# A change to a kernel

A Trainium2 kernel in Tile. Each change is traced through the code before it is run; then its result is given, and at the end why.

## The inputs

From the reference program:

~~~python
D_MODEL = 1024
BATCH = 1
SEQ = 1024
DEPTH = 1
CHUNK = 64
D_MIX = D_MODEL
D_HGRN = D_MIX // 2
D_CONV = D_MIX - D_HGRN
HGRN_HEAD_DIM = 128
HGRN_HEADS = D_HGRN // HGRN_HEAD_DIM
CONV_WIDTH = 3
CONV_GROUPS = 8
EPS = 1e-6
IN_COLS = 4 * D_HGRN + 4 * D_CONV
kernel_name = "hgrn2_shortconv_parallel_hybrid"
_drawn_inputs = setup_inputs
def setup_inputs(seed: int = 0) -> dict:
    key = jax.random.key(seed)
    ks = jax.random.split(key, 9)
    f32 = jnp.float32
    x = jax.random.normal(ks[0], (BATCH, SEQ, D_MODEL), f32)
    norm_gain = 1.0 + 0.02 * jax.random.normal(ks[1], (DEPTH, D_MODEL), f32)
    w_in = jax.random.normal(ks[2], (DEPTH, D_MODEL, IN_COLS), f32) * D_MODEL ** -0.5
    lb_logits = 1.0 + 0.1 * jax.random.normal(ks[3], (DEPTH + 1, D_HGRN), f32)
    conv_w = jax.random.normal(ks[4], (DEPTH, CONV_WIDTH, D_CONV), f32) * CONV_WIDTH ** -0.5
    hgrn_norm_gain = 1.0 + 0.02 * jax.random.normal(ks[5], (DEPTH, D_HGRN), f32)
    conv_norm_gain = 1.0 + 0.02 * jax.random.normal(ks[6], (DEPTH, D_CONV), f32)
    w_out = jax.random.normal(ks[7], (DEPTH, D_MIX, D_MODEL), f32) * D_MIX ** -0.5
    final_norm_gain = 1.0 + 0.02 * jax.random.normal(ks[8], (D_MODEL,), f32)
    return {"x": x, "norm_gain": norm_gain, "w_in": w_in, "lb_logits": lb_logits,
            "conv_w": conv_w, "hgrn_norm_gain": hgrn_norm_gain,
            "conv_norm_gain": conv_norm_gain, "w_out": w_out,
            "final_norm_gain": final_norm_gain}
def setup_inputs(seed=0):
    import zlib
    import numpy as np
    out = dict(_drawn_inputs(seed))
    spreads = {}
    factors = {}
    for name, (base, spread) in spreads.items():
        noise = np.random.default_rng([zlib.crc32(name.encode()), seed]).standard_normal(out[name].shape)
        drawn = base * np.exp(spread * noise) if base else spread * noise
        out[name] = __import__('jax').numpy.asarray(drawn.astype(out[name].dtype))
    for name, factor in factors.items():
        out[name] = (out[name] * factor).astype(out[name].dtype)
    return out
~~~

## The kernel

This version passes the check below.

~~~python
import heapq
from contextlib import ExitStack
import concourse.bass as bass
import concourse.tile as tile
from concourse import mybir
from concourse.masks import make_identity
from concourse._compat import with_exitstack
F32 = mybir.dt.float32
F32R = mybir.dt.float32r
I32 = mybir.dt.int32
AF = mybir.ActivationFunctionType
ALU = mybir.AluOpType
PSUM = bass.MemoryType.PSUM
P = 128
D = 1024
S = 1024
NK = D // P
NT = S // P
W = 512
NH = 4
CH = 64
EPS = 1e-6
NWARM = 8
STEP = 16
SPACE = 7
LEAD = 5
NHL = 6
C_NG, C_HLB, C_CW, C_CG, C_HG = 0, 8, 16, 28, 32
NCOL = 36
A11, A12, A22, S1, S2, S3, S4 = range(7)
OPERAND = {"M1": (A11, "B11"), "M2": (A12, "B21"), "M3": (S4, "B22"), "M4": (A22, "T4"), "M5": (S1, "T1"),
           "M6": (S2, "T2"), "M7": (S3, "T3")}
ORDER = ["M1", "M5", "M2", "M6", "M3", "M4", "M7"]
NPLAIN = 2
PLAIN = ["P5", "P6", "P7", "P8", "P1", "P2", "P3", "P4"]
OPERAND.update({"P1": (A11, "B11"), "P2": (A12, "B21"), "P3": (A11, "B12"), "P4": (A12, "B22"), "P5": (S3, "B11"),
                "P6": (S4, "B21"), "P7": (S3, "B12"), "P8": (S4, "B22")})
class Stream:
    def __init__(self, nc):
        self.T, self.n, self.heap, self.work, self.seq, self.last = nc.tensor, 0, [], [], 0, 0
    def mm(self, *args, **kw):
        self.T.matmul(*args, **kw)
        self.n += 1
        self.due()
        if self.heap and self.heap[0][0] <= self.n and self.n >= self.last + SPACE:
            self.last = self.n
            heapq.heappop(self.heap)[2]()
            self.due()
    def due(self):
        while self.work and self.work[0][0] <= self.n:
            heapq.heappop(self.work)[2]()
    def later(self, delay, fn):
        heapq.heappush(self.heap, (self.n + delay, self.seq, fn))
        self.seq += 1
    def at(self, delay, *fns):
        for fn in fns:
            heapq.heappush(self.work, (self.n + delay, self.seq, fn))
            self.seq += 1
    def flush(self):
        while self.heap or self.work:
            q = min((q for q in (self.work, self.heap) if q), key=lambda q: q[0][0])
            self.n = max(self.n, q[0][0])
            heapq.heappop(q)[2]()
@with_exitstack
def hybrid_block(ctx: ExitStack, tc: tile.TileContext, xT, x, wv, wpair, wout, cols, fgain, out):
    nc = tc.nc
    A, V, G, T = nc.scalar, nc.vector, nc.gpsimd, nc.tensor
    const = ctx.enter_context(tc.tile_pool(name="const", bufs=1))
    hip = ctx.enter_context(tc.tile_pool(name="hip", bufs=NHL))
    lop = ctx.enter_context(tc.tile_pool(name="lop", bufs=NHL))
    rawp = ctx.enter_context(tc.tile_pool(name="rawp", bufs=6))
    tmp = ctx.enter_context(tc.tile_pool(name="tmp", bufs=8))
    qk = ctx.enter_context(tc.tile_pool(name="qk", bufs=2))
    sm = ctx.enter_context(tc.tile_pool(name="sm", bufs=2))
    dram = ctx.enter_context(tc.tile_pool(name="dram", bufs=2, space=bass.MemoryType.DRAM))
    psa = ctx.enter_context(tc.tile_pool(name="psa", bufs=1, space=PSUM))
    psb = ctx.enter_context(tc.tile_pool(name="psb", bufs=2, space=PSUM))
    pst = ctx.enter_context(tc.tile_pool(name="pst", bufs=2, space=PSUM))
    ctx.enter_context(tc.manual_schedule(engines={mybir.EngineType.PE, mybir.EngineType.SP, mybir.EngineType.Activation, mybir.EngineType.DVE, mybir.EngineType.Pool}))
    pe = Stream(nc)
    BUFS = {"tmp": 8, "keep": 3, "cn": 3}
    def t512(name, tag="tmp"):
        return tmp.tile([P, W], F32, tag=tag, name=name, bufs=BUFS[tag])
    def bank_a(i, name):
        return psa.tile([P, W], F32, tag=f"ps{i}", name=name)
    def f32(ap):
        return ap.bitcast(F32)
    XH = const.tile([P, 7, 4, W], F32R, name="XH")
    XL = const.tile([P, 7, 4, W], F32R, name="XL")
    rst = const.tile([P, NT], F32, name="rst")
    vo = const.tile([P, NT, W], F32, name="vo")
    mb = const.tile([P, 4, S], F32, name="mb")
    col = const.tile([P, NCOL], F32, name="col")
    epsc = const.tile([P, 1], F32, name="epsc")
    ones = const.tile([P, 1], F32, name="ones")
    zeros = const.tile([P, 1], F32, name="zeros")
    ident = const.tile([P, P], F32, name="ident")
    pa = [bank_a(t, f"pv{t}") for t in range(4)]
    V.memset(zeros, 0.0)
    V.memset(epsc, EPS)
    V.memset(ones, 1.0)
    mhalf = const.tile([P, NT], F32, name="mhalf")
    V.memset(mhalf, -0.5)
    for _ in range(NWARM):
        T.matmul(pa[3][:, :P], zeros.to_broadcast([P, P]), zeros.to_broadcast([P, P]), start=True, stop=True)
    make_identity(nc, ident)
    x0 = {}
    def x_at(hf, k):
        return x0[k] if hf == 0 else mb[:, k % 4, (k // 4) * W:(k // 4 + 1) * W]
    def v_parts(hf, k):
        b = ((S2, S1), (S3, S4))[hf][k // 4]
        return XH[:, b, k % 4, :], XL[:, b, k % 4, :]
    wvs = {}
    def split(hi, lo, src):
        A.copy(hi, src)
        V.tensor_tensor(lo, src, f32(hi), op=ALU.subtract)
    def load_wv(k):
        if k < 4:
            hi, lo = XH[:, A22, k, :], XL[:, A22, k, :]
        else:
            hi = hip.tile([P, W], F32R, tag="hi", name=f"wvh{k}")
            lo = lop.tile([P, W], F32R, tag="lo", name=f"wvl{k}")
        raw = rawp.tile([P, W], F32, tag="raw", name=f"wv{k}")
        nc.sync.dma_start(raw, wv[k])
        split(hi, lo, raw)
        wvs[k] = hi, lo
    V_ORDER = [range(NK), [4, 5, 6, 7, 0, 1, 2, 3]]
    def load_x(hf, k):
        if hf == 0:
            x0[k] = t512(f"x0_{k}")
        at = x_at(hf, k)
        hi, lo = v_parts(hf, k)
        g = col[:, C_NG + k:C_NG + k + 1]
        nc.sync.dma_start(at, xT[k, :, hf * W:(hf + 1) * W])
        if hf == 0 and k == 0:
            nc.sync.dma_start(col, cols)
        A.activation(hi, at, AF.Copy, scale=g)
        V.scalar_tensor_tensor(lo, at, g, f32(hi), op0=ALU.mult, op1=ALU.subtract)
    ssx = const.tile([P, 2, 4], F32, name="ssx")
    ssy = const.tile([P, 4], F32, name="ssy")
    def row_sum(t):
        xr = vo[:, 2 * t:2 * t + 2, :]
        nc.sync.dma_start(xr, x[t * P:(t + 1) * P, :].rearrange("p (a c) -> p a c", c=W))
        A.activation(xr, xr, AF.Square, accum_out=ssx[:, 0, t:t + 1])
    def half_row_sum(i):
        t, a = divmod(i, 2)
        xr = t512(f"xr{i}", "keep" if i < 3 else "cn") if i < 6 else qk.tile([P, W], F32, tag="kh", name=f"xr{i}")
        nc.sync.dma_start(xr, x[(4 + t) * P:(5 + t) * P, a * W:(a + 1) * W])
        A.activation(xr, xr, AF.Square, accum_out=(ssy if a else ssx[:, 1])[:, t:t + 1])
    def rsqrt(ap):
        G.tensor_tensor(ap, ap, mhalf[:, :ap.shape[1]], op=ALU.pow)
    def stats(hf):
        r = rst[:, 4 * hf:4 * hf + 4]
        if hf == 1:
            V.tensor_tensor(ssx[:, 1], ssx[:, 1], ssy, op=ALU.add)
        A.activation(r, ssx[:, hf], AF.Identity, bias=epsc, scale=1.0 / D)
        rsqrt(r)
    prs = {}
    def spread(hf):
        prs[hf] = pst.tile([P, W], F32, tag="t", name=f"pr{hf}")
        for t in range(4):
            T.transpose(prs[hf][:, t * P:(t + 1) * P], rst[:, 4 * hf + t:4 * hf + t + 1].to_broadcast([P, P]), ident)
    def normalise(hf, k):
        at = x_at(hf, k)
        V.scalar_tensor_tensor(at, at, col[:, C_NG + k:C_NG + k + 1], prs[hf], op0=ALU.mult, op1=ALU.mult)
    def split_a(b, k, fn=split):
        fn(XH[:, b, k, :], XL[:, b, k, :], x_at(*{A11: (0, k), A12: (0, k + 4), A22: (1, k + 4)}[b]))
    SUMS = {S3: ((0, 0), (0, 0), (1, 0), ALU.subtract), S1: ((1, 0), (1, 0), (1, 4), ALU.add),
            S2: ((1, 4), (1, 4), (0, 0), ALU.subtract), S4: ((0, 4), (0, 4), (1, 4), ALU.subtract)}
    def x_sum(which, k, eng):
        (h0, k0), (h1, k1), (h2, k2), op = SUMS[which]
        eng.tensor_tensor(x_at(h0, k + k0), x_at(h1, k + k1), x_at(h2, k + k2), op=op)
    def split_sum(which, k):
        h0, k0 = SUMS[which][0]
        split(XH[:, which, k, :], XL[:, which, k, :], x_at(h0, k + k0))
    def v_mms(hf, tiles, k):
        xh, xl = v_parts(hf, k)
        wh, wl = wvs[k]
        for t, p_ in enumerate(tiles):
            c = slice(t * P, (t + 1) * P)
            pe.mm(p_, xh[:, c], wh, start=(k == V_ORDER[hf][0]), stop=False)
            pe.mm(p_, xh[:, c], wl, start=False, stop=False)
            pe.mm(p_, xl[:, c], wh, start=False, stop=(k == V_ORDER[hf][-1]))
    def v_out(hf, t, p_):
        A.activation(vo[:, 4 * hf + t, :], p_, AF.Copy, scale=rst[:, 4 * hf + t:4 * hf + t + 1])
    mask = const.tile([P, P], F32, name="mask")
    G.memset(mask, 1.0)
    G.affine_select(out=mask, in_=mask, pattern=[[1, P]], compare_op=ALU.is_ge, fill=0.0, base=0,
                    channel_multiplier=-1)
    bones = const.tile([P, 2], F32, name="bones")
    G.memset(bones, 0.0)
    G.memset(bones[0:64, 0:1], 1.0 / 64)
    G.memset(bones[64:128, 1:2], 1.0 / 64)
    NS = 3
    scbuf = [const.tile([P, P], F32, name=f"sc{i}") for i in range(NS)]
    for s_ in scbuf:
        G.memset(s_, 0.0)
    pe.later(7 * 12 + 6, lambda: spread(0))
    for k in range(NK):
        load_wv(k)
        load_x(0, k)
        if 2 <= k < 6:
            row_sum(k - 2)
        if k == 6:
            stats(0)
        if k == NK - 1:
            load_x(1, V_ORDER[1][0])
            load_x(1, V_ORDER[1][1])
            half_row_sum(0)
            half_row_sum(1)
        v_mms(0, pa, k)
    lbt = const.tile([P, 4, NH], F32, name="lbt")
    l0, l1 = col[:, C_HLB:C_HLB + NH], col[:, C_HLB + NH:C_HLB + 2 * NH]
    V.tensor_tensor(lbt[:, 0], l0, l1, op=ALU.max)
    V.tensor_tensor(lbt[:, 1], l0, lbt[:, 0], op=ALU.subtract)
    V.tensor_tensor(lbt[:, 2], l1, lbt[:, 0], op=ALU.subtract)
    ex = const.tile([P, 2, NH], F32, name="ex")
    A.activation(ex, lbt[:, 1:3], AF.Exp)
    V.tensor_tensor(lbt[:, 3], ex[:, 0], ex[:, 1], op=ALU.add)
    V.reciprocal(lbt[:, 3], lbt[:, 3])
    lb = const.tile([P, NH], F32, name="lb")
    V.tensor_tensor(lb, ex[:, 0], lbt[:, 3], op=ALU.mult)
    oml = const.tile([P, NH], F32, name="oml")
    V.tensor_scalar(oml, lb, -1.0, 1.0, op0=ALU.mult, op1=ALU.add)
    npair = wpair.shape[0]
    products = [(n, m) for n in range(npair) for m in (PLAIN if n < NPLAIN else ORDER)]
    raws, sums, ops = {}, {}, {}
    prepared = {(0, name) for name in ("B11", "B21", "B12", "B22")}
    def fetch(n, *names):
        for name in names:
            raws.setdefault(n, {})[name] = rawp.tile([P, W], F32, tag="raw", name=f"{name}_{n}")
            nc.sync.dma_start(raws[n][name], wpair[n, ("B11", "B12", "B22", "B21").index(name)])
    def t_sum(n, name):
        b = raws[n]
        x, y = {"T1": ("B12", "B11"), "T2": ("B22", "T1"), "T3": ("B22", "B12"), "T4": ("B21", "T2")}[name]
        sums[n, name] = pst.tile([P, W], F32, tag="t", name=f"{name}_{n}")
        V.tensor_tensor(sums[n, name], b[x], b[y] if y in b else sums[n, y], op=ALU.subtract)
    def split_w(g):
        n, step = products[g]
        name = OPERAND[step][1]
        src = raws[n][name] if name in raws[n] else sums[n, name]
        hi = hip.tile([P, W], F32R, tag="hi", name=f"h{name}_{n}")
        lo = lop.tile([P, W], F32R, tag="lo", name=f"l{name}_{n}")
        A.copy(hi, src)
        pe.at(5, lambda: V.tensor_tensor(lo, src, f32(hi), op=ALU.subtract))
        ops[n, name] = hi, lo
    def prepare(g):
        if g >= len(products):
            return
        n, step = products[g]
        name = OPERAND[step][1]
        if (n, name) in prepared:
            return
        prepared.add((n, name))
        if name[0] == "T" and (n, name) not in sums:
            if name == "T4" and (n, "T2") not in sums:
                t_sum(n, "T2")
            t_sum(n, name)
        pe.at(14 if name[0] == "T" else 6, lambda: split_w(g))
        if n + 1 < npair and step in ("M6", "M7"):
            some = {"M6": ("B11", "B12", "B21"), "M7": ("B22",)}[step]
            pe.at(4, lambda: fetch(n + 1, *[b for b in some if b not in raws.get(n + 1, {})]))
    def product(ps, a, w, first, last=True, resumed=False):
        wh_, wl_ = w
        more = {} if not resumed else {"skip_group_check": True}
        for k in range(4):
            c = slice(k * P, (k + 1) * P)
            pe.mm(ps, wh_[:, c], XH[:, a, k, :], start=(first and k == 0), stop=False, **more)
            pe.mm(ps, wh_[:, c], XL[:, a, k, :], start=False, stop=False, **more)
            pe.mm(ps, wl_[:, c], XH[:, a, k, :], start=False, stop=(last and k == 3), **more)
    def bank_b(name):
        return psb.tile([P, W], F32, tag="ps", name=name)
    where = {}
    order = [2, 3, 0, 1]
    for n in range(NPLAIN, npair):
        where[n] = dict(zip("bdae", order))
        order = [order[2], order[1], order[3], order[0]]
    banks, kept = {}, {}
    def keep(name, n, ps):
        kept[n, name] = t512(f"{name}_{n}", "keep")
        A.copy(kept[n, name], ps)
    def run(g, handlers):
        n, step = products[g]
        c11, c12, c22, c21 = handlers
        if n < NPLAIN:
            i = int(step[1])
            if i % 2:
                banks[n, "p"] = bank_a({1: 0, 3: 1, 5: 2, 7: 3}[i], f"p{i}_{n}")
            ps = banks[n, "p"]
            prepare(g + LEAD)
            product(ps, OPERAND[step][0], ops[n, OPERAND[step][1]], i % 2 == 1, i % 2 == 0)
            if i % 2 == 0:
                {2: c11, 4: c12, 6: c21, 8: c22}[i](ps, None if i < 5 else rs1)
            return
        key = {"M1": "b", "M2": "a", "M3": "d", "M4": "e", "M5": "d", "M6": "b", "M7": "b"}[step]
        first = step in ("M1", "M2", "M4", "M5")
        if first:
            i = where[n][key]
            banks[n, key] = bank_a(i, f"p{key}_{n}")
        ps = banks[n, key]
        prepare(g + LEAD)
        product(ps, OPERAND[step][0], ops.pop((n, OPERAND[step][1])), first, resumed=not first)
        if step in ("M1", "M4", "M5", "M6"):
            keep({"M1": "m1", "M4": "m4", "M5": "m5", "M6": "u2"}[step], n, ps)
        elif step == "M2":
            c11(ps, kept.pop((n, "m1")))
        elif step == "M3":
            c12(ps, kept.pop((n, "u2")))
        else:
            c22(ps, kept.pop((n, "m5")))
            c21(ps, kept.pop((n, "m4")))
    def add(out_, ps, t):
        if t is None:
            A.copy(out_, ps)
        else:
            V.tensor_tensor(out_, ps, t, op=ALU.mult if t is rs1 else ALU.add)
    def head(h):
        gates = [None, None]
        gts = sm.tile([P, NT, 2], F32, tag="gt", name=f"gt{h}")
        qhs, khs = [None, None], {}
        lbc, omc = lb[:, h:h + 1], oml[:, h:h + 1]
        def forget(hf):
            lag = (24, 128)[hf] if h == 0 else 0
            def on(ps, t):
                nm = f"{h}_{hf}"
                if not (h == 0 and khs):
                    for i in (0, 1) if h == 0 else (hf,):
                        khs[i] = qk.tile([P, W], F32, tag="kh", name=f"kh{h}_{i}")
                f = khs[hf]
                add(f, ps, t)
                pe.at(lag + 4, lambda: A.activation(f, f, AF.Sigmoid),
                      lambda: A.activation(f, f, AF.Identity, scale=omc, bias=lbc))
                pe.at(lag + 20, lambda: decays(f, nm))
            def decays(kh, nm):
                e = t512(f"e{nm}")
                ev = e.rearrange("p (a b c) -> p a b c", b=2, c=CH)
                khv = kh.rearrange("p (a b c) -> p a b c", b=2, c=CH)
                gt = gts[:, 4 * hf:4 * hf + 4]
                gates[hf] = kh, e
                def scan(c0):
                    V.tensor_tensor_scan(e[:, c0:c0 + CH], kh[:, c0:c0 + CH], zeros.to_broadcast([P, CH]), 1.0,
                                         op0=ALU.mult, op1=ALU.add)
                for i in range(8):
                    pe.at(i, lambda i=i: scan(i * CH))
                pe.at(16, lambda: A.copy(gt, ev[:, :, :, CH - 1]),
                      lambda: A.activation(kh, kh, AF.Identity, scale=-1.0, bias=ones))
                def inverse():
                    ei = t512(f"ei{nm}")
                    eis.append(ei)
                    eis.append(ei.rearrange("p (a b c) -> p a b c", b=2, c=CH))
                eis = []
                gap = (5, 9)[hf]
                pe.at(9, inverse)
                for i in range(4):
                    pe.at(9 + gap * i, lambda c0=i * P: V.reciprocal(eis[0][:, c0:c0 + P], e[:, c0:c0 + P]))
                pe.at(10 + 4 * gap - 3, lambda: G.tensor_tensor(kh, kh, eis[0], op=ALU.mult),
                      lambda: G.tensor_tensor(ev[:, :, 0, :], ev[:, :, 0, :],
                                              eis[1][:, :, 0, CH - 1:CH].to_broadcast([P, 4, CH]), op=ALU.mult),
                      lambda: G.tensor_tensor(khv[:, :, 0, :], khv[:, :, 0, :],
                                              gt[:, :, 0:1].to_broadcast([P, 4, CH]), op=ALU.mult))
            return on
        def query(hf):
            lag = (62, 182)[hf] if h == 0 else (38, 78)[hf]
            def on(ps, t):
                if qhs[hf] is None:
                    for i in (0, 1) if h == 0 else (hf,):
                        qhs[i] = qk.tile([P, W], F32, tag="qh", name=f"qh{h}_{i}")
                add(qhs[hf], ps, t)
                pe.at(lag, lambda: V.tensor_tensor(qhs[hf], qhs[hf], gates[hf][1], op=ALU.mult))
            return on
        gg = sm.tile([P, NT - 1], F32, tag="gg", name=f"gg{h}")
        kts, states, decayed = {}, {}, {}
        def scores(pr):
            hf, a = divmod(pr, 4)
            n_ = f"{h}_{pr}"
            kp, qp = gates[hf][0][:, a * P:(a + 1) * P], qhs[hf][:, a * P:(a + 1) * P]
            psc = psb.tile([P, 2, P], F32, tag="ps", name=f"psc{n_}")
            T.matmul(psc[:, 0], kp, qp, start=True, stop=True)
            T.transpose(psc[:, 1], kp, ident)
            kts[pr] = sm.tile([P, P], F32, tag="kt", name=f"kt{n_}", bufs=3)
            pe.at(2, lambda: A.copy(kts[pr], psc[:, 1]),
                  lambda: V.copy_predicated(scbuf[(h * NT + pr) % NS], mask.bitcast(I32), psc[:, 0]))
        def combine(pr):
            hf, a = divmod(pr, 4)
            n_ = f"{h}_{pr}"
            qp = qhs[hf][:, a * P:(a + 1) * P]
            vp = vo[:, pr, h * P:(h + 1) * P]
            sc, state = scbuf[(h * NT + pr) % NS], states.get(pr)
            po = psb.tile([P, 2, P], F32, tag="ps", name=f"po{n_}")
            if pr < NT - 1:
                T.matmul(po[:, 1], kts[pr], vp, start=True, stop=True)
            if state is not None:
                T.matmul(po[:, 0], qp, state, start=True, stop=False)
            T.matmul(po[:, 0], sc, vp, start=(state is None), stop=True)
            def after():
                if pr == 0:
                    V.tensor_tensor(gg[:, 0:3], gts[:, 0:3, 1], gts[:, 1:4, 0], op=ALU.mult)
                if pr == 2:
                    V.tensor_tensor(gg[:, 3:], gts[:, 3:NT - 1, 1], gts[:, 4:NT, 0], op=ALU.mult)
                if pr < NT - 1:
                    st = sm.tile([P, P], F32, tag="state", name=f"st{n_}")
                    g = gg[:, pr:pr + 1]
                    if state is None:
                        V.tensor_scalar(st, po[:, 1], g, None, op0=ALU.mult)
                    else:
                        V.scalar_tensor_tensor(st, po[:, 1], g, decayed[pr], op0=ALU.mult, op1=ALU.add)
                    states[pr + 1] = st
                A.copy(vp, po[:, 0])
                A.activation(po[:, 0], po[:, 0], AF.Square, accum_out=ssa[:, h, pr:pr + 1])
            def decay():
                decayed[pr + 1] = sm.tile([P, P], F32, tag="dec", name=f"dec{n_}")
                A.activation(decayed[pr + 1], states[pr + 1], AF.Copy, scale=gg[:, pr + 1:pr + 2])
            pe.at(2, after)
            if pr < NT - 1:
                if pr < NT - 2:
                    pe.at(6, decay)
                    pe.later(STEP // 2, lambda: scores(pr + 2))
                pe.later(STEP, lambda: combine(pr + 1))
            else:
                pe.at(8, lambda: head_norm(h))
        def start():
            pe.later(0, lambda: scores(0))
            pe.later(8, lambda: scores(1))
            pe.later(STEP + 4, lambda: combine(0))
        return (forget(0), query(0), query(1), forget(1)), start
    ssa = const.tile([P, NH, NT], F32, name="ssa")
    def head_norm(h):
        s = ssa[:, h, :]
        A.activation(s, s, AF.Identity, bias=epsc, scale=1.0 / P)
        pe.at(3, lambda: rsqrt(s))
        def scale(hf):
            ov = vo[:, 4 * hf:4 * hf + 4, h * P:(h + 1) * P]
            G.tensor_tensor(ov, ov, s[:, 4 * hf:4 * hf + 4].unsqueeze(2).to_broadcast([P, 4, P]), op=ALU.mult)
        pe.at(8, lambda: scale(0))
        pe.at(16, lambda: scale(1))
    def conv_y(j, hf):
        return mb[:, j, hf * W:(hf + 1) * W]
    def conv_in(j):
        cw = [col[:, C_CW + 3 * j + i:C_CW + 3 * j + i + 1] for i in range(3)]
        us = [None, None]
        cs = [None, None]
        def tap(hf, i):
            y, cu = conv_y(j, hf), us[hf]
            V.scalar_tensor_tensor(y[:, i:], cu[:, :W - i], cw[2 - i], y[:, i:], op0=ALU.mult, op1=ALU.add)
            if hf == 1:
                V.scalar_tensor_tensor(y[:, :i], us[0][:, W - i:], cw[2 - i], y[:, :i], op0=ALU.mult, op1=ALU.add)
        def mult(hf):
            V.tensor_tensor(us[hf], us[hf], cs[hf], op=ALU.mult)
        def conv(hf):
            A.activation(conv_y(j, hf), us[hf], AF.Copy, scale=cw[2])
            pe.at(7, lambda: tap(hf, 1))
            pe.at(13, lambda: tap(hf, 2))
        def on_u(hf):
            def on(ps, t):
                us[hf] = t512(f"us{j}_{hf}", "tmp" if j else "cn")
                add(us[hf], ps, t)
                if hf == 1 and j:
                    pe.at(3, lambda: mult(1))
                    pe.at(7, lambda: conv(1))
            return on
        def on_c(hf):
            def on(ps, t):
                cs[hf] = t512(f"c{j}_{hf}", "tmp" if j else "keep")
                add(cs[hf], ps, t)
                if hf == 0 or j == 0:
                    pe.at(3, lambda: mult(hf))
                if hf == 0:
                    pe.at(7 if j else 90, lambda: conv(0))
                    if j == 0:
                        pe.at(100, lambda: conv(1))
            return on
        return on_u(0), on_c(0), on_c(1), on_u(1)
    def conv_out(j):
        cg = col[:, C_CG + j:C_CG + j + 1]
        def norm(hf, sq):
            nm = f"{j}_{hf}"
            pss = psb.tile([P, 2, 4], F32, tag="ps", name=f"pss{nm}")
            for t in range(4):
                T.matmul(pss[:, :, t], sq[:, t * P:(t + 1) * P], bones, start=True, stop=True)
            r2 = sm.tile([P, 2, 4], F32, tag="r2", name=f"r2{nm}")
            pe.at(3, lambda: A.activation(r2, pss, AF.Identity, bias=epsc, scale=1.0))
            pe.at(10, lambda: rsqrt(r2.rearrange("p g t -> p (g t)")))
            def to_rows():
                prr = psb.tile([2 * 4, P], F32, tag="ps", name=f"prr{nm}")
                T.transpose(prr, r2.rearrange("p g t -> p (g t)"), ident)
                rr = sm.tile([2 * 4, P], F32, tag="rr", name=f"rr{nm}", bufs=1)
                pe.at(2, lambda: A.copy(rr, prr))
                pe.at(9, lambda: store(rr))
            def store(rr):
                rows = dram.tile([2 * 4, P], F32, tag="rows", name=f"rows{nm}")
                nc.sync.dma_start(rows, rr)
                pe.at(22, lambda: load(rows))
            def load(rows):
                rs2 = t512(f"rs2{nm}", "cn")
                for g in range(2):
                    nc.sync.dma_start(rs2[g * 64:(g + 1) * 64, :],
                                      rows[g * 4:(g + 1) * 4].rearrange("t p -> (t p)").partition_broadcast(64))
                pe.at(28, lambda: scale(rs2))
            def scale(rs2):
                y = conv_y(j, hf)
                V.scalar_tensor_tensor(y, y, cg, rs2, op0=ALU.mult, op1=ALU.mult)
            pe.later(28, to_rows)
        def on_b(hf):
            def on(ps, t):
                y = conv_y(j, hf)
                b = t512(f"b{j}_{hf}", "cn")
                add(b, ps, t)
                pe.at(4, lambda: V.tensor_tensor(y, y, b, op=ALU.mult))
                pe.at(14, lambda: A.activation(b, y, AF.Square))
                pe.later(60 if j == 0 else 44, lambda: norm(hf, b))
            return on
        def on_z(hf):
            def on(ps, t):
                y = conv_y(j, hf)
                z, sg = t512(f"z{j}_{hf}"), t512(f"sg{j}_{hf}")
                add(z, ps, t)
                pe.at(9, lambda: A.activation(sg, z, AF.Sigmoid))
                pe.at(14, lambda: G.tensor_tensor(z, z, sg, op=ALU.mult))
                pe.at(20, lambda: G.tensor_tensor(y, y, z, op=ALU.mult))
            return on
        return on_b(0), on_z(0), on_z(1), on_b(1)
    place = {4: (A11, 0), 5: (A11, 2), 6: (A12, 0), 7: (A12, 2), 0: (S2, 0), 1: (S2, 2), 2: (S1, 0), 3: (S1, 2)}
    def mixed(part, k, hf):
        b, u = place[k]
        return part[:, b, u + hf, :]
    def put(k, hf, src):
        hi = mixed(XH, k, hf)
        A.copy(hi, src)
        pe.at(4, lambda: V.tensor_tensor(mixed(XL, k, hf), src, f32(hi), op=ALU.subtract))
    gated = {}
    def gate_a(i):
        def on(j, hf):
            def on_(ps, t):
                z = t512(f"za{j}_{hf}")
                sg = qk.tile([P, W], F32, tag="kh", name=f"sga{j}_{hf}")
                add(z, ps, t)
                pe.at(4, lambda: A.activation(sg, z, AF.Sigmoid))
                pe.at(10, lambda: G.tensor_tensor(z, z, sg, op=ALU.mult))
                gated[j, hf] = z
                def channels():
                    pt = bank_b(f"pt{j}_{hf}")
                    for t_ in range(4):
                        T.transpose(pt[:, t_ * P:(t_ + 1) * P], vo[:, 4 * hf + t_, j * P:(j + 1) * P], ident)
                    pe.at(3, lambda: V.scalar_tensor_tensor(z, pt, col[:, C_HG + j:C_HG + j + 1], z, op0=ALU.mult,
                                                            op1=ALU.mult))
                pe.later(28 if i == 0 else 38, channels)
            return on_
        return on(2 * i, 0), on(2 * i + 1, 0), on(2 * i + 1, 1), on(2 * i, 1)
    tiles = [bank_b("pv4"), bank_b("pv5"), bank_a(0, "pv6"), bank_a(1, "pv7")]
    rs1 = t512("rs1", "keep")
    pe.later(62, lambda: spread(1))
    pe.at(66, lambda: A.copy(rs1, prs[1]))
    first = ("B11", "B21", "B12", "B22")
    L = lambda k: lambda: load_x(1, k)
    N = lambda hf, *ks: [lambda k=k: normalise(hf, k) for k in ks]
    B = lambda b, *ks: [lambda k=k: split_a(b, k) for k in ks]
    X = lambda s, *ks: [lambda k=k: x_sum(s, k, V) for k in ks]
    XS = lambda s, *ks: [lambda k=k: split_sum(s, k) for k in ks]
    O = lambda hf, *ts: [lambda t=t: v_out(hf, t, (pa, tiles)[hf][t]) for t in ts]
    H = lambda *js: [lambda i=i: half_row_sum(i) for i in js]
    SW = lambda g: [lambda: split_w(g)]
    work = {
        0: O(0, 0, 1) + N(0, 0) + [L(6)] + O(0, 2) + N(0, 1) + O(0, 3) + H(2, 3) + N(0, 2),
        1: [L(7)] + N(0, 3, 4) + H(4, 5) + N(0, 5) + B(A11, 0),
        2: [L(0), lambda: fetch(0, *first)] + H(6, 7) + N(0, 6, 7) + B(A11, 1),
        3: [L(1)] + B(A11, 2, 3) + [lambda: stats(1)] + B(A12, 0),
        4: [L(2)] + SW(0) + B(A12, 1, 2),
        5: [L(3)] + SW(1) + B(A12, 3),
        6: N(1, 0, 4) + SW(2),
        7: N(1, 1, 5) + SW(3),
        8: O(1, 0, 1) + N(1, 2, 6) + [lambda: fetch(1, *first)] + O(1, 2, 3),
        9: N(1, 3, 7),
        10: X(S3, 0, 1),
        11: X(S3, 2, 3),
        12: X(S1, 0, 1) + B(A22, 0),
        13: X(S1, 2, 3) + B(A22, 1),
        14: B(A22, 2, 3) + XS(S1, 0),
        15: XS(S1, 1, 2),
        16: XS(S1, 3) + X(S2, 0),
        17: X(S2, 1, 2, 3) + [lambda: fetch(2, "B11", "B12", "B22", "B21")],
        18: XS(S2, 0, 1) + X(S4, 0),
        19: XS(S2, 2, 3) + X(S4, 1),
        20: XS(S3, 0, 1) + X(S4, 2),
        21: XS(S3, 2, 3) + X(S4, 3),
        22: XS(S4, 0, 1),
        23: XS(S4, 2),
        24: XS(S4, 3),
    }
    for i, todo in work.items():
        for j, fn in enumerate(todo):
            pe.at(12 * i + j * 10 // len(todo), fn)
    for k in V_ORDER[1]:
        v_mms(1, tiles, k)
    wo = {}
    OUT_ORDER = [4, 5, 6, 7, 0, 1, 2, 3]
    def load_out(n, k):
        i = OUT_ORDER.index(k)
        if n == 1:
            hi, lo = [part[:, (S3, A22)[i // 4], i % 4, :] for part in (XH, XL)]
        elif i >= NHL:
            hi, lo = [part[:, S4, i - NHL, :] for part in (XH, XL)]
        else:
            hi = hip.tile([P, W], F32R, tag="hi", name=f"woh{k}")
            lo = lop.tile([P, W], F32R, tag="lo", name=f"wol{k}")
        raw = rawp.tile([P, W], F32, tag="raw", name=f"wo{n}_{k}")
        nc.sync.dma_start(raw, wout[n, k])
        wo[n, k] = hi, lo
        def go():
            A.copy(hi, raw)
            pe.at(3, lambda: V.tensor_tensor(lo, raw, f32(hi), op=ALU.subtract))
        return go
    tasks = []
    for h in range(NH):
        tasks += [(conv_in(h), None), head(h), (conv_out(h), None)]
    tasks += [(gate_a(0), None), (gate_a(1), None)]
    for g, (n, step) in enumerate(products):
        if n == npair - 1:
            i = ORDER.index(step)
            if i == 1:
                for k in (4, 5):
                    put(k, 0, conv_y(k - 4, 0))
            if i == 3:
                put(6, 0, conv_y(2, 0))
            if i == 5:
                put(7, 0, conv_y(3, 0))
            if i == 4:
                for k in (0, 1):
                    pe.at(4 + 4 * k, lambda k=k: put(k, 0, gated[k, 0]))
            if i == 6:
                pe.at(10, lambda: pe.at(10, lambda: put(2, 0, gated[2, 0])))
            for k in {2: [0], 3: [1], 4: [2], 5: [3, 6], 6: [4, 7]}.get(i, ()):
                pe.at(16, load_out(0, OUT_ORDER[k]))
        run(g, tasks[n][0])
        if step == "M7" and n % 3 == 1 and n < 3 * NH:
            pe.at(62, tasks[n][1])
        if n == 1 and step == "P4":
            pe.at(108, tasks[1][1])
    ssr = const.tile([P, 2, NT], F32, name="ssr")
    rf = const.tile([P, NT], F32, name="rf")
    groups = [[0, 1]] + [[t] for t in range(2, NT)]
    jobs = [(0, g) for g in groups] + [(1, [t]) for t in range(NT)]
    xres, r0, r1 = {}, {}, {}
    ssl = const.tile([P, 1], F32, name="ssl")
    def out_mms(ps, slots, n, ks, c0=0, c1=W):
        for k in ks:
            hi, lo = wo[n, k]
            wh, wl = hi[:, c0:c1], lo[:, c0:c1]
            for p_, t in zip(ps, slots):
                p_ = p_[:, c0:c1]
                c = slice(t % 4 * P, (t % 4 + 1) * P)
                xh, xl = mixed(XH, k, t // 4)[:, c], mixed(XL, k, t // 4)[:, c]
                pe.mm(p_, xh, wh, start=(k == OUT_ORDER[0]), stop=False)
                pe.mm(p_, xh, wl, start=False, stop=False)
                pe.mm(p_, xl, wh, start=False, stop=(k == OUT_ORDER[-1]))
    def residual(i):
        if i < len(jobs):
            n, g = jobs[i]
            for t in g:
                xres[n, t] = t512(f"xo{n}_{t}")
                nc.sync.dma_start(xres[n, t], x[t * P:(t + 1) * P, n * W:(n + 1) * W])
    residual(0)
    residual(1)
    gf = [qk.tile([P, W], F32, tag="qh", name=f"gf{n}") for n in range(2)]
    for n in range(2):
        nc.sync.dma_start(gf[n], fgain[n * W:(n + 1) * W].partition_broadcast(P))
    pe.at(14, load_out(0, OUT_ORDER[5]))
    pe.at(30, lambda: put(3, 0, gated[3, 0]))
    for i, k in enumerate((4, 5, 6, 7)):
        pe.at(20 + 6 * i, lambda k=k: put(k, 1, conv_y(k - 4, 1)))
    for i, k in enumerate((0, 1, 3, 2)):
        pe.at(44 + 6 * i, lambda k=k: put(k, 1, gated[k, 1]))
    for i in range(NK):
        pe.at(80 + 12 * i, lambda k=OUT_ORDER[i]: load_out(1, k)())
    free = list(order)
    for i, (n, g) in enumerate(jobs):
        last = i == len(jobs) - 1
        for c0, c1 in [(0, W // 2), (W // 2, W)] if last else [(0, W)]:
            ps = []
            for t in g:
                ps.append(bank_a(free[0], f"po{n}_{t}_{c0}"))
                free.append(free.pop(0))
            out_mms(ps, g, n, OUT_ORDER, c0, c1)
            for t, po in zip(g, ps):
                xr = xres[n, t]
                if c0 == 0:
                    if n == 0:
                        r0[t] = vo[:, t, :]
                    else:
                        r1[t] = t512(f"r1_{t}")
                r = (r0 if n == 0 else r1)[t][:, c0:c1]
                V.tensor_tensor(r, po[:, c0:c1], xr[:, c0:c1], op=ALU.add)
                A.activation(xr[:, c0:c1], r, AF.Square, accum_out=ssr[:, n, t:t + 1] if c0 == 0 else ssl)
                if n == 0:
                    G.tensor_tensor(r, r, gf[0], op=ALU.mult)
                elif last and c0 == 0:
                    V.tensor_tensor(r, r, gf[1][:, c0:c1], op=ALU.mult)
        residual(i + 2)
        if n == 0:
            continue
        t = g[0]
        rc, ot = rf[:, t:t + 1], out[t * P:(t + 1) * P, :]
        y0, y1 = t512(f"y0_{t}", "keep"), t512(f"y1_{t}", "keep")
        V.tensor_tensor(rc, ssr[:, 0, t:t + 1], ssr[:, 1, t:t + 1], op=ALU.add)
        if last:
            V.tensor_scalar(rc, rc, 1.0 / D, EPS, op0=ALU.mult, op1=ALU.add)
            A.activation(rc, ssl, AF.Sqrt, bias=rc, scale=1.0 / D)
            V.tensor_tensor(r, r, gf[1][:, c0:c1], op=ALU.mult)
            V.reciprocal(rc, rc)
            V.tensor_scalar(y0, r0[t], rc, None, op0=ALU.mult)
            nc.sync.dma_start(ot[:, :W], y0)
            A.activation(y1[:, :W // 2], r1[t][:, :W // 2], AF.Copy, scale=rc)
            V.tensor_scalar(y1[:, W // 2:], r1[t][:, W // 2:], rc, None, op0=ALU.mult)
            nc.sync.dma_start(ot[:, W:], y1)
        else:
            A.activation(rc, rc, AF.Sqrt, bias=epsc, scale=1.0 / D)
            V.reciprocal(rc, rc)
            V.scalar_tensor_tensor(y1, r1[t], rc, gf[1], op0=ALU.mult, op1=ALU.mult)
            A.activation(y0, r0[t], AF.Copy, scale=rc)
            nc.sync.dma_start(ot[:, :W], y0)
            nc.sync.dma_start(ot[:, W:], y1)
    pe.flush()
_OUT_SHAPE = (1, S, D)
def _pack(inputs):
    import numpy as np
    x = np.asarray(inputs["x"])[0]
    w = np.asarray(inputs["w_in"])[0]
    wo = np.asarray(inputs["w_out"])[0]
    def blocks(c0, c1):
        def one(half, c):
            return w[half * W:(half + 1) * W, c:c + P].reshape(4, P, P).transpose(1, 0, 2).reshape(P, W)
        return np.stack([one(0, c0), one(0, c1), one(1, c1), one(1, c0)])
    pairs = []
    for h in range(NH):
        pairs.append((4 * W + h * P, 6 * W + h * P))
        pairs.append((W + h * P, h * P))
        pairs.append((5 * W + h * P, 7 * W + h * P))
    pairs += [(3 * W, 3 * W + P), (3 * W + 2 * P, 3 * W + 3 * P)]
    lb = np.asarray(inputs["lb_logits"]).reshape(2, NH, P).transpose(2, 0, 1).reshape(P, 2 * NH)
    cw = np.asarray(inputs["conv_w"])[0].reshape(3, 4, P).transpose(2, 1, 0).reshape(P, 12)
    ng = np.asarray(inputs["norm_gain"])[0].reshape(NK, P).T
    cg = np.asarray(inputs["conv_norm_gain"])[0].reshape(4, P).T
    hg = np.asarray(inputs["hgrn_norm_gain"])[0].reshape(4, P).T
    c = np.ascontiguousarray
    return {
        "xT": c(x.T.reshape(NK, P, S)),
        "x": c(x),
        "wv": c(w[:, 2 * W:3 * W].reshape(NK, P, W)),
        "wpair": c(np.stack([blocks(*p) for p in pairs])),
        "wout": c(np.stack([wo[:, :W].reshape(NK, P, W), wo[:, W:].reshape(NK, P, W)])),
        "cols": c(np.concatenate([ng, lb, cw, cg, hg], axis=1)),
        "fgain": c(np.asarray(inputs["final_norm_gain"])),
    }
def kernel(**inputs):
    import concourse.bacc as bacc
    from concourse.bass_utils import run_bass_kernel_spmd
    arrays = _pack(inputs)
    nc = bacc.Bacc("TRN2", target_bir_lowering=False, num_devices=1, dynamic_dma_scratch_size=256)
    args = [nc.dram_tensor(k, a.shape, mybir.dt.from_np(a.dtype), kind="ExternalInput").ap()
            for k, a in arrays.items()]
    out = nc.dram_tensor("out", (S, D), F32, kind="ExternalOutput").ap()
    with tile.TileContext(nc, schedule_with_timeline_sim=True) as tc:
        hybrid_block(tc, *args, out)
    r = run_bass_kernel_spmd(nc, [arrays], core_ids=[0])
    return r.results[0]["out"].reshape(_OUT_SHAPE)
~~~

## The check

Each version is built for the chip and then run in the instruction-level simulator with its race detector on. The run must end, and the outputs must be finite and agree with the reference within bounds. A version can fail by a data race, a semaphore race, a deadlock, NaN or inf, wrong values, a read of memory that it has not written, or a refusal by the build. The simulator fills memory that was never written with NaN and refuses most reads of bytes that still belong to an earlier tile. Tile gives a tile its slot at its first write; tiles of one tag take their slots in the order in which the code first writes them, while other ready work may be reordered; a deadlock over slots is found when the kernel is built.

## Change 1, to the kernel above

~~~diff
--- before.py
+++ after.py
@@ -65,12 +65,12 @@
 def hybrid_block(ctx: ExitStack, tc: tile.TileContext, xT, x, wv, wpair, wout, cols, fgain, out):
     nc = tc.nc
     A, V, G, T = nc.scalar, nc.vector, nc.gpsimd, nc.tensor
-    const = ctx.enter_context(tc.tile_pool(name="const", bufs=1))
     hip = ctx.enter_context(tc.tile_pool(name="hip", bufs=NHL))
     lop = ctx.enter_context(tc.tile_pool(name="lop", bufs=NHL))
     rawp = ctx.enter_context(tc.tile_pool(name="rawp", bufs=6))
     tmp = ctx.enter_context(tc.tile_pool(name="tmp", bufs=8))
     qk = ctx.enter_context(tc.tile_pool(name="qk", bufs=2))
+    const = ctx.enter_context(tc.tile_pool(name="const", bufs=1))
     sm = ctx.enter_context(tc.tile_pool(name="sm", bufs=2))
     dram = ctx.enter_context(tc.tile_pool(name="dram", bufs=2, space=bass.MemoryType.DRAM))
     psa = ctx.enter_context(tc.tile_pool(name="psa", bufs=1, space=PSUM))
@@ -87,14 +87,17 @@
         return ap.bitcast(F32)
     XH = const.tile([P, 7, 4, W], F32R, name="XH")
     XL = const.tile([P, 7, 4, W], F32R, name="XL")
-    rst = const.tile([P, NT], F32, name="rst")
     vo = const.tile([P, NT, W], F32, name="vo")
     mb = const.tile([P, 4, S], F32, name="mb")
+    ident = const.tile([P, P], F32, name="ident")
+    mask = const.tile([P, P], F32, name="mask")
+    NS = 3
+    scbuf = [const.tile([P, P], F32, name=f"sc{i}") for i in range(NS)]
+    rst = const.tile([P, NT], F32, name="rst")
     col = const.tile([P, NCOL], F32, name="col")
     epsc = const.tile([P, 1], F32, name="epsc")
     ones = const.tile([P, 1], F32, name="ones")
     zeros = const.tile([P, 1], F32, name="zeros")
-    ident = const.tile([P, P], F32, name="ident")
     pa = [bank_a(t, f"pv{t}") for t in range(4)]
     V.memset(zeros, 0.0)
     V.memset(epsc, EPS)
@@ -104,6 +107,7 @@
     for _ in range(NWARM):
         T.matmul(pa[3][:, :P], zeros.to_broadcast([P, P]), zeros.to_broadcast([P, P]), start=True, stop=True)
     make_identity(nc, ident)
+    G.tensor_tensor(vo[:, 0], vo[:, 1], mb[:, 0, :W], op=ALU.pow)
     x0 = {}
     def x_at(hf, k):
         return x0[k] if hf == 0 else mb[:, k % 4, (k // 4) * W:(k // 4 + 1) * W]
@@ -183,7 +187,6 @@
             pe.mm(p_, xl[:, c], wh, start=False, stop=(k == V_ORDER[hf][-1]))
     def v_out(hf, t, p_):
         A.activation(vo[:, 4 * hf + t, :], p_, AF.Copy, scale=rst[:, 4 * hf + t:4 * hf + t + 1])
-    mask = const.tile([P, P], F32, name="mask")
     G.memset(mask, 1.0)
     G.affine_select(out=mask, in_=mask, pattern=[[1, P]], compare_op=ALU.is_ge, fill=0.0, base=0,
                     channel_multiplier=-1)
@@ -191,8 +194,6 @@
     G.memset(bones, 0.0)
     G.memset(bones[0:64, 0:1], 1.0 / 64)
     G.memset(bones[64:128, 1:2], 1.0 / 64)
-    NS = 3
-    scbuf = [const.tile([P, P], F32, name=f"sc{i}") for i in range(NS)]
     for s_ in scbuf:
         G.memset(s_, 0.0)
     pe.later(7 * 12 + 6, lambda: spread(0))
@@ -658,12 +659,12 @@
             for t in g:
                 xres[n, t] = t512(f"xo{n}_{t}")
                 nc.sync.dma_start(xres[n, t], x[t * P:(t + 1) * P, n * W:(n + 1) * W])
+    pe.at(14, load_out(0, OUT_ORDER[5]))
     residual(0)
     residual(1)
     gf = [qk.tile([P, W], F32, tag="qh", name=f"gf{n}") for n in range(2)]
     for n in range(2):
         nc.sync.dma_start(gf[n], fgain[n * W:(n + 1) * W].partition_broadcast(P))
-    pe.at(14, load_out(0, OUT_ORDER[5]))
     pe.at(30, lambda: put(3, 0, gated[3, 0]))
     for i, k in enumerate((4, 5, 6, 7)):
         pe.at(20 + 6 * i, lambda k=k: put(k, 1, conv_y(k - 4, 1)))
~~~

### Trace

1. The hunks in order.
 - Pool order: `const` is opened after `qk` instead of before `hip`; SBUF base addresses move, bufs unchanged.
 - Tile declarations: `ident`, `mask`, `NS`, `scbuf` and `rst` are declared in another order inside `const`; shapes unchanged.
 - New line `G.tensor_tensor(vo[:, 0], vo[:, 1], mb[:, 0, :W], op=ALU.pow)` after `make_identity`; it reads `vo` row 1 and `mb` row 0 columns 0..511, and writes `vo` row 0.
 - The old `mask` line and the old `NS`/`scbuf` lines are removed.
 - `pe.at(14, load_out(0, OUT_ORDER[5]))` moves above `residual(0)`, so its DMA is issued before the residual and `gf` loads.

2. Space. No tile is added or resized, and the pools keep their bufs. `const` uses bufs=1 with distinct names, so the sum is the same apart from padding, which goes per tile and not per order. The passing total carries over because the set of tiles is identical.

3. Names. `mask` is first used at `G.memset(mask, 1.0)`, later than its new declaration. `scbuf` is first used at `for s_ in scbuf`, and `NS` in `scores`, which runs later. `rst` is first used in `stats`. Every name is bound before use.

4. The added GpSimd instruction: is each operand legal? `vo[:, 0]` and `vo[:, 1]` are [128, 512] F32 in SBUF, and `mb[:, 0, :W]` is [128, 512] F32 in SBUF. GpSimd touches no PSUM here. `ALU.pow` with `tensor_tensor` on GpSimd is already used by `rsqrt`. Shapes agree, so no refusal follows from the operand forms.

5. Who writes `vo[:, 1]` before that line? Writers of `vo` in program order: `row_sum(t)` does `nc.sync.dma_start(xr, ...)` with `xr = vo[:, 2 * t:2 * t + 2, :]`, called from the `k` loop at `2 <= k < 6`, so row_sum(0) fills rows 0 and 1 at k=2. That loop stands after the added line. `v_out` is queued in `work`, later still. Before the line stand only `V.memset` on `zeros`, `epsc`, `ones`, `mhalf`, the warm-up matmuls into `pa[3]`, and `make_identity(nc, ident)`. None writes `vo`.

6. Who writes `mb[:, 0, :W]`? `x_at(1, k)` gives `mb[:, k % 4, (k // 4) * W:...]`, written by `load_x(1, V_ORDER[1][0])` with k=4 (row 0, columns 512..1023) at k == NK-1, and by load_x(1, 0) for columns 0..511 at work slot 2. Both come after. So neither input has a writer in front of the added line.

7. Could reordering let a later DMA fill `vo[:, 1]` first? The pool engine is in the `manual_schedule` set, and dependency tracking in program order makes row_sum(0)'s DMA a write after this read. The read therefore comes first on every schedule.

8. What does such a read meet? A tile gets its slot at its first write. The added line itself writes `vo[:, 0]`, so `vo` might have its slot through that write, but `mb` has no write at all by then; its slot is not yet given when it is read. Either the tracing of a read of a never-written tile is refused, or the simulator meets bytes that were never written. Both are the read of unwritten memory. The simulator fills those bytes with NaN, so the alternative surface is a NaN result of `pow` in `vo[:, 0]`.

9. Would the NaN reach the output if the read were let through? `row_sum(0)` overwrites rows 0 and 1 by DMA before the Square, so the garbage in `vo[:, 0]` is dead. The value is harmless to the result; the fault lies in the read itself, which the check counts as a failure ("a read of memory that it has not written").

10. The moved `load_out(0, OUT_ORDER[5])`: `raw` tag with bufs 6, key k=1, i=5, so it takes `woh1`/`wol1` from `hip`/`lop`. Its position relative to other `raw`, `hi` and `lo` allocations: `residual` writes tag `tmp`, `gf` writes tag `qh`, both disjoint. Does the SP queue block? The raw DMA waits for an earlier `raw` slot to be released by `split_w` or `go` work. Those splits are queued during the final products and do not wait on the residual or `gf` loads. `pe.at(14, ...)` counts from the same `self.n` since no `pe.mm` lies between. The sequence number falls ahead of the same entries as before, so this closes.

11. Weighing. The reorderings of pools and tiles and the moved load close by steps 2, 3 and 10. The added `pow` reads `vo[:, 1]` and `mb[:, 0, :W]` with no earlier writer on any schedule, certain and early. The forecast is a read of never-written memory; a NaN report from the same instruction is the lesser alternative.

Verdict before the run: it reads memory that it has not written, or goes out of bounds (chance of passing: 3 in 100).

### Result

The version read memory that it had not written, or went out of bounds.

~~~text
RuntimeError: Attempt to read data for sbuf tensor vo_91 (id: 8) accessed memory that's uninitialized
~~~

## Trying a fix

Step 5 found this fault: `vo_91` (id: 8) in the message is the tile `vo`, whose row 1 the added pow reads before any writer. Step 6 finds the same for `mb`. Both inputs need written bytes; the tile `ones` already supplies them.

~~~diff
--- before.py
+++ after.py
@@ -108,5 +108,5 @@
         T.matmul(pa[3][:, :P], zeros.to_broadcast([P, P]), zeros.to_broadcast([P, P]), start=True, stop=True)
     make_identity(nc, ident)
-    G.tensor_tensor(vo[:, 0], vo[:, 1], mb[:, 0, :W], op=ALU.pow)
+    G.tensor_tensor(vo[:, 0], ones.to_broadcast([P, W]), ones.to_broadcast([P, W]), op=ALU.pow)
     x0 = {}
     def x_at(hf, k):
~~~

Both inputs now come from `ones`, filled by `V.memset(ones, 1.0)` earlier, so every byte read is written and the power is 1. `row_sum(0)` overwrites `vo` row 0 after this write, before it is read. No tile is added, so the space total stands. The new risk is two broadcast inputs in one GpSimd instruction, though one is already used in `scale`. The moved load has its `raw` slot freed by earlier splits, so a pass is likely. Chance of passing: 92 in 100.

The patched version passed the check.

The run confirms that written inputs from `ones` clear the fault and that no second one shows; it was not run on a chip. The patch cures the fault and keeps the added `pow` instruction, giving up its original operands and adding one wait on `V.memset(ones, 1.0)`. The pool order, tile order and moved `load_out` passed along with it, though no run tested any of them alone.

## Why change 1 failed

The deciding rule is the check's own: most reads of unwritten memory fail, this one among them, even where the result is later overwritten. Before the change nothing read `vo` or `mb` ahead of the load loop, so the DMA loads always came first.

By the code a chip's outputs would not be harmed: `row_sum(0)` overwrites rows 0 and 1 before its Square, so the power is dead. That is not run.

The trace in hindsight. The forecast was right. Steps 5, 6 and 7 decided it. Step 3 slips, without effect: `NS` is first used in `range(NS)` where `scbuf` is declared, one line below its binding, and not in `scores`. The message settles the alternative left open in step 8: it is an uninitialised read of `vo`, not a NaN report.

To carry over. When a change adds or moves an instruction that reads a tile, find for every input slice a write of those bytes that comes before the read; a result that is later overwritten does not excuse an unwritten input under this check.
